# A change to a kernel

A Trainium2 kernel in raw Bass. Each change is traced through the code before it is run; then its result is given, and at the end why.

## The inputs

From the reference program:

~~~python
D_MODEL = 2048
BATCH = 1
SEQ = 256
DEPTH = 1
D_FF = 5632
A_HEADS = 8
A_HEAD_DIM = 128
Q_LORA = 512
KV_LORA = 256
IDX_HEADS = 16
IDX_DIM = 128
TOPK_MAX = 256
Q_BLOCK = 128
B_HEADS = 8
B_HEAD_DIM = 128
CONV_WIDTH = 4
CHUNK = 64
B_WIDTH = B_HEADS * B_HEAD_DIM
D_MIX = A_HEADS * A_HEAD_DIM + B_WIDTH
IN_SPLITS = (Q_LORA, KV_LORA, IDX_DIM, IDX_HEADS, B_WIDTH, B_WIDTH, B_WIDTH, B_WIDTH, B_HEADS, B_HEADS)
D_IN = sum(IN_SPLITS)
DEEPNORM_ALPHA = (2.0 * DEPTH) ** 0.25
DEEPNORM_BETA = (8.0 * DEPTH) ** -0.25
EPS = 1e-6
kernel_name = 'hybrid_dsa_gdn_macaron_block'
~~~

The reference program's inputs, by name, type and shape:

~~~text
x: float32 [1, 256, 2048]
ffn1_w_gate: float32 [1, 2048, 5632]
ffn1_w_up: float32 [1, 2048, 5632]
ffn1_w_down: float32 [1, 5632, 2048]
ln1_g: float32 [1, 2048]
ln1_b: float32 [1, 2048]
w_in: float32 [1, 2048, 5024]
q_norm_g: float32 [1, 512]
kv_norm_g: float32 [1, 256]
w_uq: float32 [1, 512, 8, 128]
w_uk: float32 [1, 8, 128, 256]
w_uv: float32 [1, 8, 256, 128]
w_q_idx: float32 [1, 512, 2048]
k_idx_ln_g: float32 [1, 128]
k_idx_ln_b: float32 [1, 128]
conv_w: float32 [1, 4, 3072]
a_log: float32 [1, 8]
dt_bias: float32 [1, 8]
o_norm_g: float32 [1, 128]
w_out: float32 [1, 2048, 2048]
ln2_g: float32 [1, 2048]
ln2_b: float32 [1, 2048]
ffn2_w_gate: float32 [1, 2048, 5632]
ffn2_w_up: float32 [1, 2048, 5632]
ffn2_w_down: float32 [1, 5632, 2048]
ln3_g: float32 [1, 2048]
ln3_b: float32 [1, 2048]
~~~

## The kernel

This version passes the check below. Parts that the changes do not touch are left out, as marked.

~~~python
from contextlib import ExitStack
import concourse.bass as bass
from concourse import mybir
ALU = mybir.AluOpType
ACT = mybir.ActivationFunctionType
F32 = mybir.dt.float32
F32R = mybir.dt.float32r
I32 = mybir.dt.int32
AX_X = mybir.AxisListType.X
P = 128
BANK = 512
EPS = 1e-6
# ... lines 13 to 38 left out
        at, loads = 0, [0] * RAW_SLOTS
# ... lines 40 to 55 left out
        earlier = sum(ring_place(v, n, RAW_SLOTS) == s for v in range(u))
# ... lines 57 to 63 left out
        same = [v for v in range(u) if ring_place(v, n, slots) == s]
# ... lines 65 to 78 left out
def hybrid_block(nc, x, x_t, ffn1_w_gate, ffn1_w_up, ffn1_w_down, ln1_g, ln1_b, w_in, q_norm_g, kv_norm_g,
                 w_uq, w_uk, w_uv, w_q_idx, k_idx_ln_g, k_idx_ln_b, conv_w, a_log, dt_bias, o_norm_g,
                 w_out, ln2_g, ln2_b, ffn2_w_gate, ffn2_w_up, ffn2_w_down, ln3_g, ln3_b, out):
    T = x.shape[1] // P
# ... lines 83 to 88 left out
    AH, AD = w_uq.shape[2], w_uq.shape[3]
    ID = k_idx_ln_g.shape[1]
    IH = w_q_idx.shape[2] // ID
    BH = a_log.shape[1]
# ... lines 93 to 128 left out
    with ExitStack() as ctx:
        base = 16512
        MZ = base + 104 * KB
        def at(name, offset, shape, dt=F32):
# ... lines 133 to 154 left out
        pair_quarter = mz("pair_quarter", 63.5, [P, 6, P // 2])
# ... lines 156 to 168 left out
        kbT = mz("kbT", 40.5, [P, 2, BH // 2, P])
# ... lines 170 to 172 left out
        aT = mz("aT", 82.5, [P, T, BH, P])
        aiT = mz("aiT", 16, [P, T, BH, P])
        yinv = mz("yinv", 32.5, [P, T, BH, P // 2])
        lev = mz("lev", 36.5, [P, T, BH, P // 2])
        xinv = mz("xinv", 40.5, [P, T, BH, P // 2])
        t1 = mz("t1", 8, [P, T, BH, P // 2])
        thz = mz("thz", 12, [P, 2, BANK])
        yfull = mz("yfull", 74.5, [P, T, BH, P])
# ... lines 181 to 206 left out
        ident = at("ident", cz, [P, P])
# ... lines 208 to 229 left out
        acc1 = psum("acc1", [P, 2, BANK])
        tp = psum("tp", [P, 4, BANK])
# ... lines 232 to 238 left out
        sem = Sems()
# ... lines 240 to 247 left out
        def load_unit(sp, p, it, u, src):
            s = ring_place(u, st.phases[p].units, RAW_SLOTS)
            free = st.freed(p, it, u, RAW_SLOTS)
            if free is not None:
# ... lines 252 to 275 left out
        def split_hi(act, p, it, u):
# ... lines 277 to 280 left out
            if free is not None:
                wait(act, unit_used, free)
            act.activation(hi[:, s, :, 0:w], raw[:, r, :, 0:w], ACT.Copy).then_inc(hi_done, 1)
        def split_lo(dve, p, it, u):
# ... lines 285 to 288 left out
            dve.tensor_tensor(lo[:, s, :, 0:w], raw[:, r, :, 0:w], hi[:, s, :, 0:w].bitcast(F32),
                              ALU.subtract).then_inc(lo_done, 1)
# ... lines 291 to 302 left out
        def unit_mm(pe, p, it, u, acc, free, n_chunk, moving, stat, kt0, first, last, a_done=None):
# ... lines 304 to 306 left out
            for half in range(2):
                if first and n_chunk is not None:
# ... lines 309 to 311 left out
                else:
                    for c in range(2):
                        cols = slice((2 * half + c) * P, (2 * half + c) * P + P)
# ... lines 315 to 324 left out
                if half == 0 and last and a_done is not None:
# ... lines 326 to 356 left out
        def quarter_bank(q, t):
            return tp[:, NORM_ORDER.index((q, t)) % 4]
        def tile_to_xT_pe(pe, e, q, t):
# ... lines 360 to 364 left out
            for k in range(4):
                ins = pe.transpose(quarter_bank(q, t)[:, k * P:k * P + P],
                                   resid[:, t, (4 * q + k) * P:(4 * q + k + 1) * P], ident[:])
            ins.then_inc(sem("xT_ps"), 1)
        def tile_to_xT_act(act, e, q, t):
            act.wait_ge(sem("xT_ps"), quarter_of(e, q, t))
            act.activation(xT[:, 4 * q:4 * q + 4, 0, t * P:t * P + P],
                           quarter_bank(q, t).rearrange("p (k s) -> p k s", k=4), ACT.Copy).then_inc(sem("xT_hi"), 1)
        def tile_to_xT_dve(dve, e, q, t):
            dve.wait_ge(sem("xT_hi"), 4 + quarter_of(e, q, t))
            dve.tensor_tensor(xT[:, 4 * q:4 * q + 4, 1, t * P:t * P + P],
                              quarter_bank(q, t).rearrange("p (k s) -> p k s", k=4),
                              xT[:, 4 * q:4 * q + 4, 0, t * P:t * P + P].bitcast(F32),
                              ALU.subtract).then_inc(sem("xT_lo"), 1)
# ... lines 379 to 453 left out
        def tp_pair(i):
            return tp[:, 2 * i:2 * i + 2, :].rearrange("p b (k s) -> p (b k) s", k=2)
        def first_hi(act, kt, landed, done):
            act.wait_ge(landed, 16)
            act.activation(xT[:, kt, 0, :], x_raw[:, kt, :], ACT.Copy).then_inc(done, 1)
        def to_xT_act(act, q):
            if q == 0:
                first_hi(act, slice(0, UNIT_KT), sem("x_first"), sem("xT_hi_first"))
                split_first_hi(act)
                split_hi(act, F1GU, 0, 1)
                first_hi(act, slice(UNIT_KT, 4), sem("x_loaded0"), sem("xT_hi"))
                return
            first_hi(act, slice(4 * q, 4 * q + 4), sem(f"x_loaded{q}"), sem("xT_hi"))
        def entry_act(act, u):
            q = FIRST_X.get(u)
            if q is not None:
                to_xT_act(act, q)
        def first_lo(dve, kt, hi, n, done):
            dve.wait_ge(hi, n)
            dve.tensor_tensor(xT[:, kt, 1, :], x_raw[:, kt, :], xT[:, kt, 0, :].bitcast(F32),
                              ALU.subtract).then_inc(done, 1)
        def to_xT_dve(dve, q):
            if q == 0:
                first_lo(dve, slice(0, UNIT_KT), sem("xT_hi_first"), 1, sem("xT_lo_first"))
                split_first_lo(dve)
                split_lo(dve, F1GU, 0, 1)
                first_lo(dve, slice(UNIT_KT, 4), sem("xT_hi"), 1, sem("xT_lo"))
                return
            first_lo(dve, slice(4 * q, 4 * q + 4), sem("xT_hi"), q + 1, sem("xT_lo"))
        def entry_dve(dve, u):
            q = FIRST_X.get(u)
            if q is not None:
# ... lines 486 to 494 left out
        def norm_columns(dve, e, t, cols, done):
            dve.wait_ge(sem("ln_rstd"), T * e + t + 1)
            dve.wait_ge(sem("ln_gains"), 32 * (e + 1))
            dve.scalar_tensor_tensor(out=resid[:, t, cols], in0=resid[:, t, cols], scalar=mv[:, t, 0:1],
                                     in1=ln_g[:, cols], op0=ALU.subtract, op1=ALU.mult).then_inc(sem("ln_mid"), 1)
            dve.wait_ge(sem("ln_mid"), done)
            dve.scalar_tensor_tensor(out=resid[:, t, cols], in0=resid[:, t, cols], scalar=rstd[:, t:t + 1],
                                     in1=ln_b[:, cols], op0=ALU.mult, op1=ALU.add).then_inc(sem("ln_out"), 1)
        def norm_tile(dve, e, q, t):
            norm_columns(dve, e, t, slice(q * BANK, q * BANK + BANK), T * OUT_CHUNKS * e + NORM_ORDER.index((q, t)) + 1)
        def last_pieces(dve, t):
            for n, (tile, c0, c1) in enumerate(LAST_PIECES):
                if tile == t:
                    norm_columns(dve, 2, t, slice(c0, c1), 2 * T * OUT_CHUNKS + n + 1)
# ... lines 509 to 526 left out
        def norm_gains(pool, g, b):
            for dst, src in ((ln_g, g), (ln_b, b)):
                pool.dma_start(dst[:], src.to_broadcast([P, D])).then_inc(sem("ln_gains"), 16)
# ... lines 530 to 539 left out
        def split_first_hi(act):
            for k, (landed, done) in enumerate(((sem("raw_first"), sem("first_split")), (raw_loaded[0], hi_done))):
                act.wait_ge(landed, 16)
                act.activation(whi[:, 0, k, :], raw[:, 0, k, :], ACT.Copy).then_inc(done, 1)
        def split_first_lo(dve):
            for k, (hi, done) in enumerate(((sem("first_split"), sem("first_split")), (hi_done, lo_done))):
                dve.wait_ge(hi, 1)
                dve.tensor_tensor(wlo[:, 0, k, :], raw[:, 0, k, :], whi[:, 0, k, :].bitcast(F32),
                                  ALU.subtract).then_inc(done, 1)
# ... lines 549 to 582 left out
        def hT_pe(pe, f, c):
            for half in range(2):
                pe.wait_ge(acc1_free[half], c + n1[GU[f]])
            for k in range(4):
                for t in range(T):
                    ins = pe.transpose(tp[:, k // 2, (k % 2) * S + t * P:(k % 2) * S + t * P + P],
                                       gated[:, t, k * P:k * P + P], ident[:])
            ins.then_inc(sem("hT_ps"), 1)
        def hT_act(act, f, c):
            act.wait_ge(sem("hT_ps"), c + f * GATE_CHUNKS)
            act.activation(hT[:, bass.ds(4 * (c - 1), 4), 0, :], tp_pair(0), ACT.Copy).then_inc(sem("hT_hi"), 1)
        def hT_dve(dve, f, c):
            dve.wait_ge(sem("hT_hi"), c + f * GATE_CHUNKS)
            dve.tensor_tensor(hT[:, bass.ds(4 * (c - 1), 4), 1, :], tp_pair(0),
                              hT[:, bass.ds(4 * (c - 1), 4), 0, :].bitcast(F32), ALU.subtract)\
# ... lines 598 to 719 left out
                        hT_dve(dve, f, GATE_CHUNKS)
                if isinstance(c, int) and c == OUT_CHUNKS - 1:
                    exit_tiles(dve, 2 * f, DN[f], 0.25 / ALPHA)
                else:
                    into_resid(dve, DN[f], c, 0.25 / ALPHA, DOWN_U)
            if f == 0:
                dve.wait_ge(sem("x_resid"), 16)
            down(0, True, 0)
            with dve.Fori(1, OUT_CHUNKS - 1) as c:
                down(c, False, 0)
            down(OUT_CHUNKS - 1, False, 0 if last else SPLIT_SLOTS)
        NEG = -1e30
        SOFTMAX = [(0, slice(0, AH)), (1, slice(0, AH // 2)), (1, slice(AH // 2, AH))]
        EXPS = (AH, AH + AH // 2, 2 * AH)
        CAUSAL_FILL, TAKEN = -3e38, -3.3e38
        G8 = BH // 2
        GROUPS = [(t, hh) for t in range(T) for hh in range(2)]
        SQ_ORDER = [(i, t, hh) for i in (1, 0) for t, hh in GROUPS]
        SQ_GROUPS = len(SQ_ORDER)
        LEVELS = 5
        ITEMS = 3 * T * LEVELS + 2 * T
# ... lines 741 to 746 stand in the diff
        def sm(name):
            return small[:, NAMES.index(name)]
        def two(name):
            i = NAMES.index(name)
            return small[:, i:i + 2].rearrange("p a t h -> p (a t h)")
        def sm_group(name, t, hh):
            return sm(name)[:, t, G8 * hh:G8 * hh + G8].unsqueeze(2).to_broadcast([P, G8, P])
        def group(tile, t, hh):
            return tile[:, t, G8 * hh:G8 * hh + G8, :]
        def heads4(bank):
            return bank.rearrange("p (h c) -> p h c", h=G8)
        def heads8(bank):
            return bank.rearrange("p (h c) -> p h c", h=BH)
        def kT_of(h, t):
            return qkvT[:, BH + h, t * P:t * P + P]
        def vT_of(h, t):
            return qkvT[:, 2 * BH + h, t * P:t * P + P]
        def qT_of(h, t):
            return qkvT[:, h, t * P:t * P + P]
        def token_bank(g):
            return acc1[:, g % 2]
        def v_bank(n):
            return tp[:, n % 2]
        def sum_bank(n):
            return tp[:, 2 + n % 2]
        def kbT_bank(n):
            return acc1[:, n % 2]
        def x_bank(t):
            return acc1[:, t]
        def y_bank(t):
            return tp[:, t]
        def item(m):
            return m // (3 * T) + 1, (m // T) % 3, m % T
        def latent_stage(w):
            return (WQI, w) if w < QI_CHUNKS * QU else (WUQ, w - QI_CHUNKS * QU)
        LATENT_UNITS = (QI_CHUNKS + UQ_CHUNKS) * QU
        def items_behind(w):
# ... lines 784 to 790 stand in the diff
                load_unit(sp, WA, 0, v, in_v[:, 2 * k:2 * k + 2, c * A_W:(c + 1) * A_W])
            for p, iters, width, col0 in ((WZ, 1, C_W, A_COLS + 3 * BW + C_ITERS * C_W),
                                          (WB, B_ITERS, BANK, A_COLS), (WC, C_ITERS, C_W, A_COLS + 3 * BW)):
                with sp.Fori(0, iters) as c:
                    for u in range(KU):
                        load_unit(sp, p, c, u, in_v[:, 2 * u:2 * u + 2, bass.ds(c * width + col0, width)])
            qi_v = w_q_idx[0].rearrange("(k p) n -> p k n", p=P)
            uq_v = w_uq[0].rearrange("(k p) h d -> p k (h d)", p=P)
            for p, view, chunks in ((WQI, qi_v, QI_CHUNKS), (WUQ, uq_v, UQ_CHUNKS)):
                for j in range(chunks):
                    for u in range(QU):
                        load_unit(sp, p, 0, j * QU + u, view[:, 2 * u:2 * u + 2, j * BANK:(j + 1) * BANK])
            out_v = w_out[0].rearrange("(k p) n -> p k n", p=P)
            with sp.Fori(0, OUT_CHUNKS) as c:
                for u in range(KU):
                    load_unit(sp, WO, c, u, out_v[:, 2 * u:2 * u + 2, bass.ds(c * BANK, BANK)])
        def mixer_pool(pool):
            pool.wait_ge(unit_used, st.index(WA, 0, 0))
            for dst, src, n in ((cq_g, q_norm_g, QR), (ckv_g, kv_norm_g, KR), (ki_g, k_idx_ln_g, ID),
                                (ki_b, k_idx_ln_b, ID)):
                pool.dma_start(dst[:], src.to_broadcast([P, n])).then_inc(sem("latent_gains"), 16)
            for dst, src, n in ((alog, a_log, BH), (dtb, dt_bias, BH), (og, o_norm_g, BD)):
                pool.dma_start(dst[:], src.to_broadcast([P, n])).then_inc(sem("delta_gains"), 16)
# ... lines 814 to 853 left out
            for rows in QUARTERS:
                mark(pool.tensor_copy(pair_quarter[rows], pair_mask[rows, :, rows]))
                mark(pool.tensor_copy(ident_quarter[rows], ident[rows, rows]))
# ... lines 857 to 872 left out
            for lvl in range(1, LEVELS + 1):
                for t in range(T):
                    if lvl == 1:
                        pool.wait_ge(sem("kk_m"), 4 * (t + 1))
                    elif lvl == 2 and t == 0:
                        pool.wait_ge(sem("y_zero"), 1)
                        pool.wait_ge(sem("t1_ps"), 1)
                    else:
                        pool.wait_ge(sem("t1_ps"), T * (lvl - 2) + t + 1)
                    pool.tensor_tensor(lev[:, t], aT[:, t, :, 0:HALF],
                                       pair_quarter[:, lvl].unsqueeze(1).to_broadcast([P, BH, HALF]), ALU.mult)\
                        .then_inc(sem("lev"), 1)
                if lvl == 1:
                    pool.wait_ge(unit_used, st.index(WQI, 0, 0))
                    pool.dma_start(wuk[:], w_uk.rearrange("(t r) h d -> r t h d", r=P)).then_inc(sem("wuk"), 16)
                    pool.wait_ge(sem("qk_m"), 4)
                    pool.wait_ge(sem("lev"), T)
                    pool.memset(yfull[LOWER, :, :, 0:HALF], 0.0).then_inc(sem("y_zero"), 1)
# ... lines 891 to 920 left out
        def score_bank(i):
            return halves(tp[:, (i + 2) % 4])
# ... lines 923 to 926 left out
        def att_second(h):
            return halves(tp[:, h // 2])[:, h % 2, :]
        def o_bank(h):
            return (acc0[:, 0], acc0[:, 1], tp[:, 2], tp[:, 3])[h % 4][:, 0:S]
        def all_heads(acc):
            return acc[:].rearrange("p b (h c) -> p (b h) c", h=4)
        def yT_banks(q):
            return (acc1[:], tp[:, 0:2])[q].rearrange("p b (k s) -> p (b k) s", k=2)
        def z_of(t):
            return zab[:, t, 0:BW].rearrange("p (h d) -> p h d", d=BD)
        def mixer_act(act):
            def read_tile(p, c, units, dst, t, col0=0):
# ... lines 939 to 943 left out
                act.activation(dst[:, t, bass.ds(c * w + col0, w)], acc0[:, t, 0:w], ACT.Copy)\
                   .then_inc(acc0_free[t], 1)
            def read_latents(c, t):
                act.wait_ge(unit_used, st.index(WA, 0, (KU + 4, 2 * KU)[c]))
                act.activation(lat[:, t, c * A_W:c * A_W + A_W], (acc0, acc1)[c][:, t, 0:A_W], ACT.Copy)\
# ... lines 949 to 977 left out
            def qkv_chunk(c, prev):
# ... lines 979 to 988 left out
                for half in range(2):
# ... lines 990 to 993 left out
                    act.activation(xs[:, 2 * half:2 * half + 2, TAPS - 1:], halves(acc0[:, half]), ACT.Copy)\
# ... lines 995 to 1000 left out
            def square_group(g):
# ... lines 1002 to 1004 left out
                if g < 4:
                    act.activation(group(ktok, *GROUPS[g]), heads4(token_bank(g)), ACT.Copy).then_inc(sem("ktok"), 1)
            for c in range(C_ITERS):
                for u in range(LEAD, KU + LEAD):
                    i = c * KU + u
                    split_hi(act, WC, c, u)
                    if i == 2:
                        act.wait_ge(sem("lat_ps"), 1)
                        act.activation(cqT[:, :, 0, :], tp_pair(0), ACT.Copy).then_inc(sem("cqT_hi"), 1)
                    if i == 3:
                        act.activation(ckvT[:], halves(tp[:, 2]), ACT.Copy).then_inc(sem("latT"), 1)
                        act.activation(kidxT[:], tp[:, 3, 0:S], ACT.Copy).then_inc(sem("latT"), 1)
# ... lines 1017 to 1022 left out
                    if i == 10:
                        act.wait_ge(sem("cum_ps"), 1)
                        for n, name in enumerate(("eg", "ekd")):
                            act.activation(sm(name).rearrange("p t h -> p (t h)"), tp[:, 3, 16 * n:16 * n + 16],
                                           ACT.Exp).then_inc(sem("decays"), 1)
                    if i == 12:
                        act.wait_ge(sem("qk_r"), 1)
                        act.activation(two("lq"), two("rq"), ACT.Ln).then_inc(sem("log_qk"), 1)
                        act.wait_ge(sem("log_qk"), 1)
                        act.activation(two("rq"), two("lq"), ACT.Exp, scale=-0.5).then_inc(sem("qk_r"), 1)
                    if 13 <= i < 17:
                        n = i - 13
                        act.wait_ge(sem("v_ps"), n + 1)
                        act.activation(group(vb, *GROUPS[n]), heads4(v_bank(n)), ACT.Copy).then_inc(sem("vtok"), 1)
                    if 15 <= i < 19:
                        n = i - 15
                        act.wait_ge(sem("dT_diff"), G8 * (n + 1))
                        act.activation(group(dT, *GROUPS[n]), group(dT, *GROUPS[n]), ACT.Exp).then_inc(sem("dT"), 1)
                    if 17 <= i < 21:
                        n = i - 17
                        act.wait_ge(sem("kbT_ps"), n + 1)
                        wait(act, sem("kk_ps"), n - 1)
                        act.activation(kbT[:, n % 2], heads4(kbT_bank(n)), ACT.Copy).then_inc(sem("kbT"), 1)
                    if u >= KU:
                        read_tile(WC, c, KU, zab, u - KU)
            def x_first(t):
                act.wait_ge(sem("x0_ps"), t + 1)
                act.activation(xinv[:, t], heads8(x_bank(t)), ACT.Copy).then_inc(sem("x0"), 1)
            x_first(0)
            for w in range(LATENT_UNITS):
                p, u = latent_stage(w)
                if w % 2 == 0:
                    split_hi(act, p, 0, u + LEAD)
                if u % QU == QU - 1:
                    j, dst = u // QU, (qidxT if p == WQI else qT)
                    for half in range(2):
                        if half == 0:
                            act.wait_ge(acc0a_done, n0[p] + j + 1)
                        else:
                            act.wait_ge(unit_used, st.index(p, 0, u + 1))
                        act.activation(dst[:, 4 * j + 2 * half:4 * j + 2 * half + 2, :], halves(acc0[:, half]),
                                       ACT.Copy).then_inc(acc0_free[half], 1)
                if w == 0:
                    x_first(1)
                for m in items_behind(w):
                    lvl, kind, t = item(m)
                    if kind == 0:
                        act.wait_ge(sem("t1_ps"), T * (lvl - 1) + t + 1)
                        rows = slice(0, P) if lvl <= LEVELS else LOWER
                        act.activation(t1[rows, t], heads8(x_bank(t)[rows]), ACT.Copy).then_inc(sem("t1"), 1)
                    if kind == 2:
                        act.wait_ge(sem("x_ps"), T * (lvl - 1) + t + 1)
                        rows = slice(0, P) if lvl < LEVELS else UPPER
                        act.activation(xinv[rows, t], heads8(x_bank(t)[rows]), ACT.Copy).then_inc(sem("x_up"), 1)
                if w % 2:
                    split_hi(act, p, 0, u + LEAD)
                if 1 <= w < 5:
                    t, cols = (w - 1) // 2, slice(BANK * ((w - 1) % 2), BANK * ((w - 1) % 2) + BANK)
                    act.wait_ge(acc0_free[t], n0[WQI])
                    wait(act, sem("z"), w - 2)
                    act.activation(thz[:, w % 2], zab[:, t, cols], ACT.Tanh, scale=0.5).then_inc(sem("thz"), 1)
            for i in range(SCORE_ITEMS):
                n = (i % T + 1) * P
                act.wait_ge(sem("score_ps"), i + 1)
                if i >= 4:
                    act.wait_ge(sem("score_acc"), 4 * (i // T - 2) + i % T + 3)
                act.activation(relu[:, i % 4, :, 0:n], score_bank(i)[:, :, 0:n], ACT.Relu).then_inc(sem("relu"), 1)
            for pair in range(AH // 2):
                act.wait_ge(sem("kT_ps"), pair + 1)
                act.activation(kT[:, 2 * pair:2 * pair + 2, :], kT_bank(pair), ACT.Copy).then_inc(sem("kT"), 1)
            split_hi(act, WO, 0, LEAD)
            def exps(i):
                t, heads = SOFTMAX[i]
                act.wait_ge(sem("att_nmax"), i + 1)
                prob = (prob0, prob1)[t]
                for h in range(heads.start, heads.stop):
                    act.activation(prob[:, h], prob[:, h], ACT.Exp, scale=A_SCALE, bias=nmax[:, t, h:h + 1],
                                   accum_out=psumm[:, t, h:h + 1]).then_inc(sem("prob_exp"), 1)
            def four(name, done, b, dst, acc, scale=1.0):
                act.wait_ge(sem(name + "_ps"), done)
                act.activation(dst[:, 4 * b:4 * b + 4, :], heads4(acc[:, b]), ACT.Copy, scale=scale)\
                   .then_inc(sem(name), 1)
            def values(t):
                act.wait_ge(sem("vatt_ps"), t + 1)
                act.activation(vatt[:, t], all_heads((acc1, acc0)[t]), ACT.Copy).then_inc(sem("vatt"), 1)
# ... lines 1108 to 1116 left out
            act.activation(o_first[:], all_heads(acc0), ACT.Copy).then_inc(sem("o_out"), 1)
# ... lines 1118 to 1123 left out
            act.activation(pT0[:, :, 0:P], tp[:, 0:2].rearrange("p b (h q) -> p (b h) q", h=4), ACT.Copy)\
               .then_inc(sem("pT_part0"), 1)
            act.wait_ge(sem("oq_ps"), 1)
            act.activation(o_state[:], all_heads(acc0), ACT.Copy).then_inc(sem("o_out"), 1)
            def second_keys(i):
                act.wait_ge(sem("pT_ps"), i + 1)
                act.activation(pT1[:, SOFTMAX[i][1]], heads4(pT_bank(i, 1)), ACT.Copy).then_inc(sem(f"pT_part{i}"), 1)
            second_keys(1)
            act.wait_ge(sem("o1_ps"), 1)
            act.activation(o_second[:], all_heads(acc1), ACT.Copy).then_inc(sem("o_out"), 1)
            second_keys(2)
            def oT_hi(h):
                act.wait_ge(sem("oT_ps"), h + 1)
                act.activation(xT[:, h, 0, :], o_bank(h), ACT.Copy).then_inc(sem("oT_hi"), 1)
# ... lines 1138 to 1142 left out
            for q in range(2):
                split_hi(act, WO, 0, 3 + q)
                act.wait_ge(sem("yT_ps"), q + 1)
                act.activation(xT[:, AH + 4 * q:AH + 4 * q + 4, 0, :], yT_banks(q), ACT.Copy)\
# ... lines 1147 to 1161 left out
        def pT_bank(i, key_tile):
            return (tp[:, 2 + key_tile], tp[:, key_tile])[i - 1]
        def mixer_dve(dve):
# ... lines 1165 to 1167 left out
            key = slice(QR + KR, QR + KR + ID)
# ... lines 1169 to 1179 left out
            def latent_norms(t):
                dve.wait_ge(sem("lat_rs"), 4)
                dve.wait_ge(sem("latent_gains"), 64)
                dve.scalar_tensor_tensor(out=lat[:, t, key], in0=lat[:, t, key], scalar=kmv[:, t, 0:1],
                                         in1=ki_g[:], op0=ALU.subtract, op1=ALU.mult).then_inc(sem("k_mid"), 1)
# ... lines 1185 to 1215 left out
            def gate_inputs():
# ... lines 1217 to 1219 left out
                dve.tensor_tensor(sm("xa"), zab[:, :, BW:BW + BH], dtb[:].unsqueeze(1).to_broadcast([P, T, BH]),
# ... lines 1221 to 1224 left out
            def gates():
# ... lines 1226 to 1229 left out
                dve.scalar_tensor_tensor(out=sm("g"), in0=sm("sp"), scalar=-1.0,
                                         in1=alog[:].unsqueeze(1).to_broadcast([P, T, BH]), op0=ALU.mult,
# ... lines 1232 to 1255 left out
            def decay_differences(n):
# ... lines 1257 to 1259 left out
                for k in range(G8):
                    h = G8 * hh + k
                    dve.scalar_tensor_tensor(out=dT[:, t, h], in0=sum_bank(n)[:, k * P:k * P + P],
                                             scalar=sm("lk")[:, t, h:h + 1], in1=not_ahead[:],
                                             op0=ALU.subtract, op1=ALU.add).then_inc(sem("dT_diff"), 1)
            def factors():
                dve.wait_ge(sem("qk_r"), 2)
                dve.wait_ge(sem("beta"), 1)
                dve.tensor_tensor(sm("c1"), sm("rk"), sm("beta"), ALU.mult).then_inc(sem("factors"), 1)
                dve.tensor_tensor(sm("c3"), sm("rk"), sm("ekd"), ALU.mult).then_inc(sem("factors"), 1)
                dve.tensor_scalar(sm("vbs"), sm("beta"), 0.5, None, ALU.mult).then_inc(sem("factors"), 1)
                dve.tensor_scalar(sm("qs"), sm("rq"), BD ** -0.5, None, ALU.mult).then_inc(sem("factors"), 1)
                dve.wait_ge(sem("factors"), 4)
                dve.tensor_tensor(sm("c2"), sm("c1"), sm("eg"), ALU.mult).then_inc(sem("factors"), 1)
                dve.scalar_tensor_tensor(out=sm("qs2"), in0=sm("qs"), scalar=1.0 / BD, in1=sm("qs"), op0=ALU.mult,
                                         op1=ALU.mult).then_inc(sem("factors"), 1)
            def kk_times_decay(n):
                t, hh = GROUPS[n]
                dve.wait_ge(sem("kk_ps"), n + 1)
                dve.wait_ge(sem("dT"), n + 1)
                for rows, cols in ((UPPER, slice(0, P)), (LOWER, LOWER)):
                    heads = slice(G8 * hh, G8 * hh + G8)
                    dve.tensor_tensor(aT[rows, t, heads, 0:cols.stop - cols.start], heads4(v_bank(n))[rows, :, cols],
                                      dT[rows, t, heads, cols], ALU.mult).then_inc(sem("kk_m"), 1)
            def qk_times_decay(n):
                t, hh = GROUPS[n]
                dve.wait_ge(sem("qk_ps"), n + 1)
                dve.wait_ge(sem("dT"), n + 1)
                dve.tensor_tensor(group(aiT, t, hh), heads4(sum_bank(n)), group(dT, t, hh), ALU.mult)\
# ... lines 1289 to 1298 stand in the diff
            for c in range(C_ITERS):
                for u in range(LEAD, KU + LEAD):
                    i = c * KU + u
                    split_lo(dve, WC, c, u)
                    if i == 2:
                        conv(B_ITERS - 1, 1, range(0, 2))
                    if i == 3:
                        conv(B_ITERS - 1, 1, range(2, TAPS))
                    if i == 4:
                        dve.wait_ge(sem("cqT_hi"), 1)
                        dve.tensor_tensor(cqT[:, :, 1, :], tp_pair(0), cqT[:, :, 0, :].bitcast(F32), ALU.subtract)\
                           .then_inc(sem("cqT_lo"), 1)
                    if i in (5, 6):
                        sum_group(i - 5)
                    if i == 7:
                        conv_silu(B_ITERS - 1)
                    if 7 <= i < 5 + SQ_GROUPS:
                        sum_group(i - 5)
                    if i == 12:
                        dve.wait_ge(sem("qk_ss"), SQ_GROUPS)
                        dve.tensor_scalar(two("rq"), two("rq"), 4 * EPS, None, ALU.add).then_inc(sem("qk_r"), 1)
                    if i == 11:
                        dve.wait_ge(sem("decays"), 2)
                        dve.tensor_copy(sm("gc").rearrange("p t h -> p (t h)"), tp[:, 3, 0:T * BH])\
# ... lines 1323 to 1328 left out
                    if 14 <= i < 18:
                        decay_differences(i - 14)
                    if i in (21, 22):
                        qk_times_decay(i - 21)
                    if 19 <= i < 23:
                        kk_times_decay(i - 19)
                    if i in (23, 25):
                        y_first((i - 23) // 2)
                    if i == 24:
                        qk_times_decay(2)
            for w in range(LATENT_UNITS):
                p, u = latent_stage(w)
                if w % 2 == 0:
                    split_lo(dve, p, 0, u + LEAD)
                if w == 0:
                    qk_times_decay(3)
                for m in items_behind(w):
                    lvl, kind, t = item(m)
                    if kind == 1:
                        dve.wait_ge(sem("y_ps"), T * (lvl - 1) + t + 1)
                        if lvl < LEVELS:
                            dve.tensor_tensor(yinv[:, t], yinv[:, t], heads8(y_bank(t)), ALU.subtract)\
# ... lines 1351 to 1357 stand in the diff
                                              ALU.mult).then_inc(sem("y_up"), 1)
                if w % 2:
                    split_lo(dve, p, 0, u + LEAD)
                if 2 <= w < 10:
                    i = (w - 2) % 4
                    t, cols = i // 2, slice(BANK * (i % 2), BANK * (i % 2) + BANK)
                    if w < 6:
                        dve.wait_ge(sem("thz"), i + 1)
                        dve.scalar_tensor_tensor(out=zab[:, t, cols], in0=thz[:, (i + 1) % 2], scalar=1.0,
                                                 in1=zab[:, t, cols], op0=ALU.add, op1=ALU.mult)\
                           .then_inc(sem("z"), 1)
                    else:
                        dve.wait_ge(sem("z"), i + 1)
                        zt = zab[:, t, cols].rearrange("p (h d) -> p h d", d=BD)
                        dve.tensor_tensor(zt, zt, og[:].unsqueeze(1).to_broadcast([P, G8, BD]), ALU.mult)\
                           .then_inc(sem("z"), 1)
            dve.wait_ge(sem("widx"), 1)
            for pair in range(SCORE_ITEMS // T):
                for hh in range(2):
                    for t in range(T):
                        i, n, h = T * pair + t, (t + 1) * P, 2 * pair + hh
                        dve.wait_ge(sem("relu"), i + 1)
# ... lines 1380 to 1404 left out
            for t in range(T):
                n = (t + 1) * P
                dve.wait_ge(sem("sel_raw"), t + 1)
                dve.tensor_scalar(sel[:, t, 0:n], sel[:, t, 0:n], 1.0, -NEG, ALU.subtract, ALU.mult)\
                   .then_inc(sem("sel_raw"), 1)
            def logits(t, heads):
                n = (t + 1) * P
                for h in heads:
# ... lines 1413 to 1417 left out
            def select(i):
                t, heads = SOFTMAX[i]
                n, m = (t + 1) * P, heads.stop - heads.start
                prob = (prob0, prob1)[t][:, heads]
                dve.wait_ge(sem("sel"), T)
                dve.wait_ge(sem("att_z"), AH * t + heads.stop)
                dve.tensor_tensor(prob, prob, sel[:, t, 0:n].unsqueeze(1).to_broadcast([P, m, n]), ALU.add)\
                   .then_inc(sem("att_sel"), 1)
                dve.wait_ge(sem("att_sel"), i + 1)
                dve.reduce_max(amax[:, t, heads], prob, AX_X).then_inc(sem("att_max"), 1)
                dve.wait_ge(sem("att_max"), i + 1)
                dve.tensor_scalar(nmax[:, t, heads], amax[:, t, heads], -A_SCALE, None, ALU.mult)\
                   .then_inc(sem("att_nmax"), 1)
            def normalise(i):
                t, heads = SOFTMAX[i]
                n, m = (t + 1) * P, heads.stop - heads.start
                prob = (prob0, prob1)[t][:, heads]
                dve.wait_ge(sem("prob_exp"), EXPS[i])
                dve.reciprocal(pinv[:, t, heads], psumm[:, t, heads]).then_inc(sem("pinv"), 1)
                dve.wait_ge(sem("pinv"), i + 1)
                dve.tensor_tensor(prob, prob, pinv[:, t, heads].unsqueeze(2).to_broadcast([P, m, n]), ALU.mult)\
# ... lines 1439 to 1462 left out
            def y_tile(t):
# ... lines 1464 to 1469 left out
                dve.tensor_tensor(z_of(t), z_of(t), sm("co")[:, t].unsqueeze(2).to_broadcast([P, BH, BD]), ALU.mult)\
                   .then_inc(sem("y"), 1)
            def oT_lo(h):
                dve.wait_ge(sem("oT_hi"), h + 1)
                dve.tensor_tensor(xT[:, h, 1, :], o_bank(h), xT[:, h, 0, :].bitcast(F32), ALU.subtract)\
# ... lines 1475 to 1480 left out
            dve.tensor_tensor(o_state[:], o_state[:], sm("eg")[:, 1].unsqueeze(2).to_broadcast([P, BH, BD]), ALU.mult)\
# ... lines 1482 to 1498 left out
            for q in range(2):
                split_lo(dve, WO, 0, 3 + q)
                dve.wait_ge(sem("y_hi"), q + 1)
                rows = xT[:, AH + 4 * q:AH + 4 * q + 4, :, :]
                dve.tensor_tensor(rows[:, :, 1, :], yT_banks(q), rows[:, :, 0, :].bitcast(F32), ALU.subtract)\
# ... lines 1504 to 1514 left out
        def mixer_pe(pe):
# ... lines 1516 to 1523 left out
            for t in range(T):
                for k in range(QT):
                    pe.transpose(tp_pair(0)[:, k, t * P:t * P + P], lat[:, t, k * P:k * P + P], ident[:])
                for k in range(RT):
                    pe.transpose(halves(tp[:, 2])[:, k, t * P:t * P + P], ckv[:, t, k * P:k * P + P], ident[:])
                ins = pe.transpose(tp[:, 3, t * P:t * P + P], lat[:, t, QR + KR:QR + KR + ID], ident[:])
            ins.then_inc(sem("lat_ps"), 1)
            def token_major(g):
# ... lines 1532 to 1536 left out
                for k in range(G8):
                    src = (qT_of, kT_of)[i](G8 * hh + k, t)
                    ins = pe.transpose(token_bank(g)[:, k * P:k * P + P], src, ident[:])
                ins.then_inc(sem("qk_tok"), 1)
            def running_sums():
# ... lines 1542 to 1545 left out
                for n, m in enumerate((up_to[:], later[:])):
                    ins = pe.matmul(tp[:, 3, 16 * n:16 * n + 16], m, g_all, start=True, stop=True)
                ins.then_inc(sem("cum_ps"), 1)
            def v_tokens(n):
# ... lines 1550 to 1554 left out
                for k in range(G8):
                    ins = pe.transpose(v_bank(n)[:, k * P:k * P + P], vT_of(G8 * hh + k, t), ident[:])
                ins.then_inc(sem("v_ps"), 1)
            def sums_by_row(n):
# ... lines 1559 to 1562 left out
                for k in range(G8):
                    h = G8 * hh + k
                    ins = pe.matmul(sum_bank(n)[:, k * P:k * P + P], sm("g")[:, t, h:h + 1].to_broadcast([P, P]),
                                    up_to[:], start=True, stop=True)
                ins.then_inc(sem("gbc_ps"), 1)
            def kb_transposed(n):
                if n == 0:
                    pe.wait_ge(sem("qk_sq"), SQ_GROUPS)
                wait(pe, sem("kbT"), n - 1)
                pe.wait_ge(sem("kb"), n + 1)
                for k in range(G8):
                    ins = pe.transpose(kbT_bank(n)[:, k * P:k * P + P], kb[:, n % 2, k], ident[:])
                ins.then_inc(sem("kbT_ps"), 1)
            def kk_mm(n):
                t, hh = GROUPS[n]
                if n == 0:
                    pe.wait_ge(sem("vtok"), 4)
                wait(pe, sem("kk_m"), 2 * (n - 1))
                pe.wait_ge(sem("kbT"), n + 1)
                for k in range(G8):
                    ins = pe.matmul(v_bank(n)[:, k * P:k * P + P], kT_of(G8 * hh + k, t), kbT[:, n % 2, k],
                                    start=True, stop=True)
                ins.then_inc(sem("kk_ps"), 1)
            def qk_mm(n):
                t, hh = GROUPS[n]
                if n == 0:
                    pe.wait_ge(sem("dT_diff"), G8 * 4)
                wait(pe, sem("qk_m"), n - 1)
                for k in range(G8):
                    h = G8 * hh + k
                    ins = pe.matmul(sum_bank(n)[:, k * P:k * P + P], kT_of(h, t), qT_of(h, t), start=True, stop=True)
                ins.then_inc(sem("qk_ps"), 1)
            def cols64(h):
                return slice(h * HALF, h * HALF + HALF)
# ... lines 1597 to 1606 stand in the diff
                    pe.wait_ge(sem("lev"), T * (lvl - 1) + t + 1)
                if lvl == 1:
# ... lines 1609 to 1620 stand in the diff
            def y_mm(lvl, t):
                pe.wait_ge(sem("t1"), T * (lvl - 1) + t + 1)
                for h in range(BH):
                    if lvl <= LEVELS:
                        for rows in QUARTERS:
                            ins = pe.matmul(y_bank(t)[rows, cols64(h)], t1[rows, t, h], yinv[rows, t, h],
                                            start=True, stop=True)
                    else:
                        ins = pe.matmul(y_bank(t)[UPPER, cols64(h)], t1[LOWER, t, h], yfull[LOWER, t, h, LOWER],
                                        start=True, stop=True)
# ... lines 1631 to 1642 stand in the diff
                c, u = i // KU, i % KU
                unit_mm(pe, WC, c, u, acc0, acc0_free, c + n0[WC], "w", xT, 2 * u, u == 0, u == KU - 1, acc0a_done)
                if i < 2:
                    token_major(i)
                if 4 <= i < 2 + SQ_GROUPS:
                    token_major(i - 2)
                if i == 6:
                    running_sums()
                if 10 <= i < 14:
                    v_tokens(i - 10)
                if 11 <= i < 15:
                    sums_by_row(i - 11)
                if 14 <= i < 18:
                    kb_transposed(i - 14)
                if 16 <= i < 20:
                    kk_mm(i - 16)
                if 18 <= i < 22:
                    qk_mm(i - 18)
            x_first(0)
            for w in range(LATENT_UNITS):
                p, u = latent_stage(w)
                j = u // QU
# ... lines 1665 to 1668 left out
                for m in items_behind(w):
                    lvl, kind, t = item(m)
                    (t1_mm, y_mm, x_mm)[kind](lvl, t)
            for i in range(SCORE_ITEMS):
                t, n = i % T, (i % T + 1) * P
                if i == 0:
                    pe.wait_ge(sem("qk_m"), 4)
                if i == 2:
                    pe.wait_ge(sem("y_up"), y_ups(LEVELS + 1, T - 1))
# ... lines 1678 to 1710 left out
            def head_cols(h):
                return slice((h % 4) * P, (h % 4) * P + P)
            def pT_transposes(i):
# ... lines 1714 to 1716 left out
                for k, h in enumerate(range(*SOFTMAX[i][1].indices(AH))):
                    if i == 0:
                        ins = pe.transpose(tp[:, k // 4, head_cols(k)], prob0[:, h, :], ident[:])
                    else:
                        pe.transpose(pT_bank(i, 0)[:, head_cols(k)], prob1[:, h, 0:P], ident[:])
                        ins = pe.transpose(pT_bank(i, 1)[:, head_cols(k)], prob1[:, h, P:S], ident[:])
# ... lines 1723 to 1727 left out
            for h in range(BH):
                ins = pe.matmul(acc1[:, h // 4, head_cols(h)], yfull[:, 0, h], vb[:, 0, h], start=True, stop=True)
# ... lines 1730 to 1732 left out
            for h in range(BH):
                ins = pe.matmul(acc0[:, h // 4, head_cols(h)], ktok[:, 1, h], yfull[:, 1, h], start=True, stop=True)
# ... lines 1735 to 1747 left out
            for h in range(BH):
                if h % 4 == 0:
                    pe.wait_ge(sem("state"), h // 4 + 1)
                pe.matmul(acc1[:, h // 4, head_cols(h)], yfull[:, 1, h], vb[:, 1, h], start=True, stop=False)
# ... lines 1752 to 1779 left out
            def y_transposes(q):
                for k in range(4):
                    for t in range(T):
                        pe.wait_ge(sem("y"), t + 1)
                        ins = pe.transpose(yT_banks(q)[:, k, t * P:t * P + P], z_of(t)[:, 4 * q + k], ident[:])
# ... lines 1785 to 1801 left out
        def _(sp):
            def load_x_tiles(kt, landed):
                sp.dma_start(x_raw[:, kt, :], x_t[:, kt, :]).then_inc(landed, 16)
            def load_x(q):
                load_x_tiles(slice(UNIT_KT if q == 0 else 4 * q, 4 * q + 4), sem(f"x_loaded{q}"))
            load_x_tiles(slice(0, UNIT_KT), sem("x_first"))
# ... lines 1808 to 1812 left out
            for n, (t, c0, c1) in enumerate(LAST_PIECES):
                sp.wait_ge(sem("ln_out"), 2 * T * OUT_CHUNKS + n + 1)
                cols = slice(c0, c1)
# ... lines 1816 to 1819 left out
        def _(pool):
            pool.memset(ident[:], 1.0).then_inc(sem("ident"), 1)
            pool.memset(half_neg[:], -0.5).then_inc(sem("ident"), 1)
            pool.wait_ge(sem("ident"), 2)
            pool.affine_select(out=ident[:], in_=ident[:], compare_op=ALU.is_equal, fill=0.0, base=0,
                               pattern=[[-1, P]], channel_multiplier=1).then_inc(sem("ident"), 1)
# ... lines 1826 to 1845 left out
        def _(pe):
            pe.wait_ge(sem("ident"), 3)
            for _ in range(START_WAIT):
                pe.matmul(acc0[:, 0, 0:P], ident[:], ident[:], start=True, stop=True)
# ... lines 1850 to 1876 left out
~~~

## The check

Each version is built for the chip and then run in the instruction-level simulator with its race detector on. The run must end, and the outputs must be finite and agree with the reference within bounds. A version can fail by a data race, a semaphore race, a deadlock, NaN or inf, wrong values, a read of memory that it has not written, or a refusal by the build. The simulator fills memory that was never written with NaN and refuses most reads of bytes that still belong to an earlier tile. The race detector takes semaphore waits and drains, with what follows from them, as order. Queue order serves between TensorE's matmuls and transposes, except in the row-tile case below; on another engine it does not order a compute instruction's write after an earlier compute instruction's read, whatever the distance. It also counts as data races, when nothing orders them, two engines on one PSUM bank and 32-partition quadrant, reads included; two matmuls from different row tiles of one tiling mode into one bank and quadrant; and two Pool instructions in which different Q7 cores both read or both write the same 16 partitions, the cores being counted from each operand's start partition. A wait on an engine's compute instruction covers its earlier compute instructions. Most reads of SBUF or PSUM bytes last written under another tensor's name are refused, padding included.

## Change 1, to the kernel above

~~~diff
--- before.py
+++ after.py
@@ -741,6 +741,7 @@
         HALF = P // 2
         UPPER, LOWER = slice(0, HALF), slice(HALF, P)
         QUARTERS = (UPPER, LOWER)
+        CROSSED = BH // 2
         NAMES = ["xa", "ax", "spl", "sp", "beta", "tb", "g", "eg", "ekd", "gc", "rq", "rk",
                  "c1", "c2", "c3", "vbs", "qs", "qs2", "sso", "ro", "co", "lq", "lk"]
         assert len(NAMES) <= 24
@@ -784,7 +785,14 @@
             return range(*{1: (0, 6), 3: (6, 12), 5: (12, 18), 7: (18, 24), 8: (24, 28), 9: (28, 32), 10: (32, 34)}.get(w, (0, 0)))
         def y_ups(lvl, t):
             done = T * (lvl - 1) + t + 1
-            return done + (t + 1 if lvl == LEVELS else T if lvl > LEVELS else 0)
+            return done + 3 * (t + 1 if lvl == LEVELS else T if lvl > LEVELS else 0)
+        def across(rows):
+            return LOWER if rows is UPPER else UPPER
+        def quarter_pairs():
+            for k in range(CROSSED):
+                for h, crossed in ((k, False), (CROSSED + k, True)):
+                    for rows in QUARTERS:
+                        yield h, rows, across(rows) if crossed else rows
         def mixer_loads(sp):
             in_v = w_in[0].rearrange("(k p) n -> p k n", p=P)
             for v, (c, k) in enumerate(ENTRY):
@@ -1289,10 +1297,14 @@
                    .then_inc(sem("qk_m"), 1)
             def y_first(t):
                 dve.wait_ge(sem("kk_m"), 4 * (t + 1))
-                dve.tensor_tensor(yinv[:, t], aT[:, t, :, 0:HALF],
-                                  pair_quarter[:, 0].unsqueeze(1).to_broadcast([P, BH, HALF]), ALU.mult)\
+                dve.tensor_tensor(yinv[:, t, 0:CROSSED], aT[:, t, 0:CROSSED, 0:HALF],
+                                  pair_quarter[:, 0].unsqueeze(1).to_broadcast([P, CROSSED, HALF]), ALU.mult)\
                    .then_inc(sem("pairs"), 1)
-                dve.wait_ge(sem("pairs"), t + 1)
+                for rows in QUARTERS:
+                    dve.tensor_tensor(yinv[across(rows), t, CROSSED:BH], aT[rows, t, CROSSED:BH, 0:HALF],
+                                      pair_quarter[rows, 0].unsqueeze(1).to_broadcast([HALF, BH - CROSSED, HALF]),
+                                      ALU.mult).then_inc(sem("pairs"), 1)
+                dve.wait_ge(sem("pairs"), 3 * t + 3)
                 dve.tensor_tensor(yinv[:, t], ident_quarter[:].unsqueeze(1).to_broadcast([P, BH, HALF]),
                                   yinv[:, t], ALU.subtract).then_inc(sem("y0"), 1)
             dve.wait_ge(sem("masks"), MASKS)
@@ -1351,7 +1363,12 @@
                                .then_inc(sem("y_up"), 1)
                         elif lvl == LEVELS:
                             for rows in QUARTERS:
-                                dve.tensor_tensor(yfull[rows, t, :, rows], yinv[rows, t], heads8(y_bank(t)[rows]),
+                                dve.tensor_tensor(yfull[rows, t, 0:CROSSED, rows], yinv[rows, t, 0:CROSSED],
+                                                  heads8(y_bank(t)[rows])[:, 0:CROSSED],
+                                                  ALU.subtract).then_inc(sem("y_up"), 1)
+                                dve.tensor_tensor(yfull[across(rows), t, CROSSED:BH, across(rows)],
+                                                  yinv[rows, t, CROSSED:BH],
+                                                  heads8(y_bank(t)[rows])[:, CROSSED:BH],
                                                   ALU.subtract).then_inc(sem("y_up"), 1)
                         else:
                             dve.tensor_scalar(yfull[UPPER, t, :, LOWER], heads8(y_bank(t)[UPPER]), -1.0, None,
@@ -1597,10 +1614,9 @@
             def x_first(t):
                 pe.wait_ge(sem("y0"), t + 1)
                 pe.wait_ge(sem("kbT"), 4)
-                for h in range(BH):
-                    for rows in QUARTERS:
-                        ins = pe.matmul(x_bank(t)[rows, cols64(h)], yinv[rows, t, h], ident[rows, rows],
-                                        start=True, stop=True)
+                for h, rows, to in quarter_pairs():
+                    ins = pe.matmul(x_bank(t)[to, cols64(h)], yinv[rows, t, h], ident[rows, rows],
+                                    start=True, stop=True)
                 ins.then_inc(sem("x0_ps"), 1)
             def t1_mm(lvl, t):
                 if lvl <= LEVELS:
@@ -1609,12 +1625,12 @@
                     pe.wait_ge(sem("x0"), t + 1)
                 else:
                     pe.wait_ge(sem("x_up"), T * (lvl - 2) + t + 1)
-                for h in range(BH):
-                    if lvl <= LEVELS:
-                        for rows in QUARTERS:
-                            ins = pe.matmul(x_bank(t)[rows, cols64(h)], lev[rows, t, h], xinv[rows, t, h],
-                                            start=True, stop=True)
-                    else:
+                if lvl <= LEVELS:
+                    for h, rows, to in quarter_pairs():
+                        ins = pe.matmul(x_bank(t)[to, cols64(h)], lev[rows, t, h], xinv[rows, t, h],
+                                        start=True, stop=True)
+                else:
+                    for h in range(BH):
                         ins = pe.matmul(x_bank(t)[LOWER, cols64(h)], aT[UPPER, t, h, LOWER], xinv[UPPER, t, h],
                                         start=True, stop=True)
                 ins.then_inc(sem("t1_ps"), 1)
@@ -1631,12 +1647,12 @@
                 ins.then_inc(sem("y_ps"), 1)
             def x_mm(lvl, t):
                 pe.wait_ge(sem("y_up"), y_ups(lvl, t))
-                for h in range(BH):
-                    if lvl < LEVELS:
-                        for rows in QUARTERS:
-                            ins = pe.matmul(x_bank(t)[rows, cols64(h)], yinv[rows, t, h], ident[rows, rows],
-                                            start=True, stop=True)
-                    else:
+                if lvl < LEVELS:
+                    for h, rows, to in quarter_pairs():
+                        ins = pe.matmul(x_bank(t)[to, cols64(h)], yinv[rows, t, h], ident[rows, rows],
+                                        start=True, stop=True)
+                else:
+                    for h in range(BH):
                         ins = pe.transpose(x_bank(t)[UPPER, cols64(h)], yfull[UPPER, t, h, UPPER], ident[UPPER, UPPER])
                 ins.then_inc(sem("x_ps"), 1)
             for i in range(C_ITERS * KU):
~~~

### Trace

1. Hunks in order.
- `CROSSED = BH // 2` adds a constant.
- `y_ups` adds `3 *` to its extra term. `across` swaps the halves. `quarter_pairs` yields (head, source rows, target rows).
- `y_first` splits one multiply into three: `yinv`, `aT`, `pair_quarter`, semaphore `pairs`, now awaited at 3t + 3.
- The level-5 branch in `mixer_dve` goes from two subtractions to four: `yfull`, `yinv`, `y_bank`, `y_up`.
- `x_first` writes `x_bank(t)[to, ...]` from `yinv[rows]` over `quarter_pairs()`.
- `t1_mm` does the same from `lev` and `xinv` for levels 1 to 5. Level 6 is only re-indented.
- `x_mm` does the same from `yinv` for levels 1 to 4.

2. Sizes. B_HEADS = 8, so BH = 8 and CROSSED = 4. T = 256/128 = 2 and HALF = 64. `quarter_pairs` runs k = 0..3 and yields (0,U,U), (0,L,L), (4,U,L), (4,L,U), (1,U,U), (1,L,L), (5,U,L), (5,L,U), and so on to (7,L,U). That is 16 items covering every head and half once, so `x_bank(t)` is fully written. The column range `cols64(h)` is h·64, and head 7 ends at 512, the whole bank.

3. Do the `pairs` counts fit? For t = 0 there is one increment plus two, then a wait for 3. For t = 1 the total is 6 and the wait is 3·1+3 = 6. Each wait is for everything issued so far, so no partial set can meet it. The following subtraction rewrites `yinv[:, t]` after those writes. This closes at `dve.wait_ge(sem("pairs"), 3 * t + 3)`.

4. Do the `y_up` counts fit? Levels 1 to 4 give one per t, eight in all. Level 5 gives four per t: t = 0 ends at 12, t = 1 at 16. `y_ups(5, 0)` is 9 + 3 = 12 and `y_ups(5, 1)` is 10 + 6 = 16. Level 6 gives `y_ups(6, 0)` = 11 + 6 = 17 and `y_ups(6, 1)` = 18, one increment each. The late PE wait `y_ups(LEVELS + 1, T - 1)` is 18. All agree, with no hang from here.

5. Is the data placed consistently? For a crossed head, `y_first` stores the natural UPPER quarter at `yinv[LOWER]` and the reverse. The identity piece of `ident_quarter` is the same 64×64 identity in each half, so `ident_quarter - yinv` stays right. `x_first` moves `yinv[LOWER]` to `x_bank[UPPER]`, so `xinv` is in natural order. `t1_mm` multiplies `lev[rows]` by `xinv[rows]`, both natural, and sends the product across. So `t1` is crossed, like `yinv`. `y_mm` uses `t1[rows]` with `yinv[rows]` into `y_bank[rows]`, all crossed. At level 5 `yfull[across(rows), t, CROSSED:BH, across(rows)]` puts the result back in natural order. The arithmetic is sound.

6. Are the new DVE operands legal? In `y_first` both SBUF inputs `aT[rows]` and `pair_quarter[rows, 0]` start at the same partition, 0 or 64; only the output starts in the other half. At level 5 one input is SBUF `yinv[rows]` and one is PSUM `y_bank(t)[rows]`, with a single PSUM tensor input. Shapes are [64, 4, 64] on each side. The hang the Trainium skill describes for VectorE needs two SBUF inputs in different quadrants, which does not occur. Pool's zero fill is of `yfull[LOWER, :, :, 0:HALF]`; the subtractions write the UPPER/UPPER and LOWER/LOWER blocks, as before, so they touch no new block.

7. Are the new matmul operands legal? Source rows are 64 partitions at 0 or 64, and both operands start at the same row: `yinv[rows]` with `ident[rows, rows]`, `lev[rows]` with `xinv[rows]`. The output starts at 0 or 64. A 64×64 tile at any of the four positions is formed by source start and output start, and the level-6 line `x_bank(t)[LOWER, ...]` from `aT[UPPER]` already has source 0 and output 64. Nothing here points to a refusal.

8. Now the bank. `x_bank(t)` returns `acc1[:, t]`, and `acc1` is [P, 2, BANK] with BANK = 512 fp32, or 2 KiB per t: one bank. All eight heads of one t share it. Do two row tiles meet in one bank and quadrant? In the old loop, source UPPER wrote only partitions 0–63 (quadrants 0, 1) and source LOWER only 64–127 (quadrants 2, 3). Each quadrant therefore had a single row tile.

9. In the new loop, take `x_first(0)`, first four matmuls, bank `acc1[:, 0]`:
- (0,U,U): row tile 0, quadrants 0, 1, columns 0–63.
- (0,L,L): row tile 64, quadrants 2, 3, columns 0–63.
- (4,U,L): row tile 0, quadrants 2, 3, columns 256–319.
- (4,L,U): row tile 64, quadrants 0, 1, columns 256–319.
The second and third come from different row tiles into quadrants 2, 3 of one bank. The first and fourth do the same in quadrants 0, 1. The columns are disjoint, but the rule is by bank and quadrant.

10. Is there anything between them? The loop body is a single `pe.matmul` with no wait; the only increment is `ins.then_inc(sem("x0_ps"), 1)` after the last of 16. The waits on `y0` and `kbT` come before the first. Queue order would serve between TensorE's matmuls, but not across row tiles of one tiling mode in one bank and quadrant. The Trainium skill's PSUM page says that different row tiles may not access one bank at the same time, that software must synchronise them, and that such writes raise the collision error, or at one or two columns give silently wrong sums. Each of these matmuls has 64 output columns.

11. Do other places share it? In `t1_mm` at level 1, t = 0, the same sequence goes to `acc1[:, 0]`; a middle trip (2,U,U), (2,L,L), (6,U,L), (6,L,U) and the last (3,..), (7,..) repeat the pattern. Levels 1 to 5, t = 0 and 1, all do. `x_mm` for levels 1 to 4 does too. `y_mm` for levels 1 to 5 stays straight, so each quadrant of `y_bank(t)` keeps one row tile within a call. The level-6 `t1_mm` has one row tile per call and starts after the `x_up` wait.

12. Weighing. The semaphore counts, the layout and the operands close. The unordered pair of step 9 stands on every schedule, since it lies in one straight run of PE instructions, and it is met first at `x_first(0)`, ahead of any output comparison. The values would be right if the matmuls were ordered, so no other fault competes. The forecast is a data race in PSUM: matmuls of row tiles 0 and 64 in the same bank and quadrants of `acc1[:, 0]`.

Verdict before the run: it fails with a data race (chance of passing: 4 in 100).

### Result

The version failed with a data race.

~~~text
PsumBankConflict: PSUM bank conflict (core 0): PE WRITE(acc1) and the earlier PE WRITE(acc1) both use PSUM bank 2, partitions 64-95, and nothing orders them: the earlier instruction is PE instruction #5156 and engine PE is only synchronized with PE instructions through #5110. PSUM collision: two Tensor Engine matmuls from different row tiles (stationary operands at SBUF partitions 64 and 0, tiling mode 64x64) write the same PSUM bank quadrant (partitions 64-127 and 64-127) without ordering. The PE array runs different row tiles of one tiling mode concurrently; on trn2 this is NRT error 1004 (PSUM_COLLISION) at 4 or more fp32 columns per matmul and silently wrong sums at 1-2 columns.
Prior Instruction I-7401 :  PE Matmult out=[dt.float32@acc1_set+65536:[[1024, 64], [1, 64]]] in=[dt.float32@ident_118_set+8256:[[128, 64], [1, 64]], dt.float32@yinv_87_set+65536:[[1024, 64], [1, 64]]] start_tensor_calc=True stop_tensor_calc=True tile_size=(64, 64) tile_position=(64, 64) 
Current Instruction I-7402 :  PE Matmult out=[dt.float32@acc1_set+65792:[[1024, 64], [1, 64]]] in=[dt.float32@ident_118_set:[[128, 64], [1, 64]], dt.float32@yinv_87_set+256:[[1024, 64], [1, 64]]] start_tensor_calc=True stop_tensor_calc=True tile_size=(64, 64) tile_position=(0, 64) 
~~~

## Trying a fix

Step 9 of the trace already found this: I-7401 is head 0 from `yinv[LOWER]`, tile (64, 64), and I-7402 is head 4 from `yinv[UPPER]`, tile (0, 64), both into `acc1[:, 0]`, partitions 64-127. Straight and crossed heads need separate banks; `t1_mm` and `x_mm` likewise.

~~~diff
--- before.py
+++ after.py
@@ -773,6 +773,10 @@
         def kbT_bank(n):
             return acc1[:, n % 2]
-        def x_bank(t):
-            return acc1[:, t]
+        def x_bank(t, h=0):
+            return acc1[:, t] if h < CROSSED else tp[:, 2 + t]
+        def x_out(act, dst, t, done):
+            for heads in (slice(0, CROSSED), slice(CROSSED, BH)):
+                ins = act.activation(dst[:, t, heads], heads8(x_bank(t, heads.start))[:, heads], ACT.Copy)
+            ins.then_inc(done, 1)
         def y_bank(t):
             return tp[:, t]
@@ -1056,5 +1060,5 @@
             def x_first(t):
                 act.wait_ge(sem("x0_ps"), t + 1)
-                act.activation(xinv[:, t], heads8(x_bank(t)), ACT.Copy).then_inc(sem("x0"), 1)
+                x_out(act, xinv, t, sem("x0"))
             x_first(0)
             for w in range(LATENT_UNITS):
@@ -1077,10 +1081,14 @@
                     if kind == 0:
                         act.wait_ge(sem("t1_ps"), T * (lvl - 1) + t + 1)
-                        rows = slice(0, P) if lvl <= LEVELS else LOWER
-                        act.activation(t1[rows, t], heads8(x_bank(t)[rows]), ACT.Copy).then_inc(sem("t1"), 1)
+                        if lvl <= LEVELS:
+                            x_out(act, t1, t, sem("t1"))
+                        else:
+                            act.activation(t1[LOWER, t], heads8(x_bank(t)[LOWER]), ACT.Copy).then_inc(sem("t1"), 1)
                     if kind == 2:
                         act.wait_ge(sem("x_ps"), T * (lvl - 1) + t + 1)
-                        rows = slice(0, P) if lvl < LEVELS else UPPER
-                        act.activation(xinv[rows, t], heads8(x_bank(t)[rows]), ACT.Copy).then_inc(sem("x_up"), 1)
+                        if lvl < LEVELS:
+                            x_out(act, xinv, t, sem("x_up"))
+                        else:
+                            act.activation(xinv[UPPER, t], heads8(x_bank(t)[UPPER]), ACT.Copy).then_inc(sem("x_up"), 1)
                 if w % 2:
                     split_hi(act, p, 0, u + LEAD)
@@ -1351,8 +1359,8 @@
             for w in range(LATENT_UNITS):
                 p, u = latent_stage(w)
+                if w == 0:
+                    qk_times_decay(3)
                 if w % 2 == 0:
                     split_lo(dve, p, 0, u + LEAD)
-                if w == 0:
-                    qk_times_decay(3)
                 for m in items_behind(w):
                     lvl, kind, t = item(m)
@@ -1615,6 +1623,7 @@
                 pe.wait_ge(sem("y0"), t + 1)
                 pe.wait_ge(sem("kbT"), 4)
+                pe.wait_ge(sem("qk_m"), 3 + t)
                 for h, rows, to in quarter_pairs():
-                    ins = pe.matmul(x_bank(t)[to, cols64(h)], yinv[rows, t, h], ident[rows, rows],
+                    ins = pe.matmul(x_bank(t, h)[to, cols64(h)], yinv[rows, t, h], ident[rows, rows],
                                     start=True, stop=True)
                 ins.then_inc(sem("x0_ps"), 1)
@@ -1628,5 +1637,5 @@
                 if lvl <= LEVELS:
                     for h, rows, to in quarter_pairs():
-                        ins = pe.matmul(x_bank(t)[to, cols64(h)], lev[rows, t, h], xinv[rows, t, h],
+                        ins = pe.matmul(x_bank(t, h)[to, cols64(h)], lev[rows, t, h], xinv[rows, t, h],
                                         start=True, stop=True)
                 else:
@@ -1650,5 +1659,5 @@
                 if lvl < LEVELS:
                     for h, rows, to in quarter_pairs():
-                        ins = pe.matmul(x_bank(t)[to, cols64(h)], yinv[rows, t, h], ident[rows, rows],
+                        ins = pe.matmul(x_bank(t, h)[to, cols64(h)], yinv[rows, t, h], ident[rows, rows],
                                         start=True, stop=True)
                 else:
~~~

Each quadrant of `acc1[:, t]` and `tp[:, 2 + t]` now gets one row tile per call. `qk_m` at 3 + t frees the `tp` banks, and the earlier `qk_times_decay(3)` avoids a wait cycle. The scores reuse them after PE has waited for all level-5 `t1` copies. Semaphore totals stay the same, as only the second copy increments. The main risk is a left-out user of banks 2 and 3 of `tp`, or a fault hidden so far. Chance of passing: 85 in 100.

The patched version passed the check.

The run confirms that separate banks for heads 0–3 and 4–7 cure the fault, also in `t1_mm` and `x_mm`; the patched version was not run on a chip. All crossings stay. The price is a second copy per two-bank read and PE's wait on `qk_m`. "avoids a wait cycle" is unproven: on the printed lines ACT issues w = 0's `split_hi` before its `x_first(1)`, the PE lines that would show where PE runs its `x_first(1)` are left out, and no run tested the move alone.

## Why change 1 failed

The deciding rule is that of the check and of the Trainium skill's PSUM page: two TensorE writes from different row tiles of one tiling mode may not meet unordered in one bank and quadrant. In the passing kernel the same loops used `rows` for both source and output, so within a call each quadrant received one row tile only. A chip would be harmed: the page gives error 1004 at four or more columns, and each matmul here writes 64.

The trace in hindsight. Steps 9 and 10 decided it: the "second and third" matmuls of step 9 are the reported pair, and step 10 found nothing to order them. The later collisions that step 11 lists in `t1_mm` and `x_mm` were never reached, since the check stopped at the first; the patched version puts those pairs in separate banks as well.

To carry over. When a change moves the operands or the output of matmuls that use part of the array's rows, list the row tile of every unordered TensorE write into each PSUM bank and quadrant. Disjoint columns do not separate two row tiles; another bank, another quadrant or a wait on the earlier write does.
